# A change to a kernel

A Trainium2 kernel in Tile. Each change is traced through the code before it is run; then its result is given, and at the end why.

## The inputs

From the reference program:

~~~python
D_MODEL = 2048
BATCH = 1
SEQ = 256
DEPTH = 4
N_MIXERS = 4
N_SSD = (DEPTH + 3) // 4
N_FOX = (DEPTH + 2) // 4
N_MLA = (DEPTH + 1) // 4
N_S5 = DEPTH // 4
ALPHA = (2.0 * DEPTH) ** 0.25
BETA = (8.0 * DEPTH) ** -0.25
LN_EPS = 1e-5
RMS_EPS = 1e-6
Q_BLOCK = 128
SSD_EXPAND = 2
SSD_D_INNER = SSD_EXPAND * D_MODEL
SSD_HEADDIM = 64
SSD_HEADS = SSD_D_INNER // SSD_HEADDIM
SSD_GROUPS = 8
SSD_STATE = 128
SSD_CONV = 4
SSD_CHUNK = 128
SSD_CONV_DIM = SSD_D_INNER + 2 * SSD_GROUPS * SSD_STATE
SSD_IN_DIM = SSD_D_INNER + SSD_CONV_DIM + SSD_HEADS
DT_PROJ_SCALE = 0.1
FOX_HEADS = 16
FOX_HEAD_DIM = D_MODEL // FOX_HEADS
FOX_WIDTH = FOX_HEADS * FOX_HEAD_DIM
FOX_IN_DIM = 4 * FOX_WIDTH + FOX_HEADS
FGATE_PROJ_SCALE = 0.1
MLA_HEADS = 16
MLA_Q_RANK = 512
MLA_KV_RANK = 512
MLA_NOPE = 128
MLA_ROPE = 64
MLA_V = 128
MLA_WIDTH = MLA_HEADS * MLA_V
MLA_IN_DIM = MLA_Q_RANK + MLA_KV_RANK + MLA_ROPE + MLA_WIDTH
ROPE_BASE = 10000.0
S5_WIDTH = D_MODEL
S5_GROUP = 16
~~~

The reference program's inputs, by name, type and shape:

~~~text
x: float32 [1, 256, 2048]
positions: int32 [1, 256]
ln_g: float32 [4, 2048]
ln_b: float32 [4, 2048]
ssd_w_in: float32 [1, 2048, 10304]
ssd_conv_w: float32 [1, 4, 6144]
ssd_conv_b: float32 [1, 6144]
ssd_dt_bias: float32 [1, 64]
ssd_a_log: float32 [1, 64]
ssd_d: float32 [1, 64]
ssd_norm_w: float32 [1, 4096]
ssd_w_out: float32 [1, 4096, 2048]
fox_w_in: float32 [1, 2048, 8208]
fox_f_bias: float32 [1, 16]
fox_w_out: float32 [1, 2048, 2048]
mla_w_in: float32 [1, 2048, 3136]
mla_q_norm: float32 [1, 512]
mla_kv_norm: float32 [1, 512]
mla_w_q_up: float32 [1, 512, 3072]
mla_w_kv_up: float32 [1, 512, 4096]
mla_w_out: float32 [1, 2048, 2048]
s5_w_in: float32 [1, 2048, 4096]
s5_lambda_re: float32 [1, 128, 64]
s5_lambda_im: float32 [1, 128, 64]
s5_log_step: float32 [1, 128]
s5_b_re: float32 [1, 128, 64, 16]
s5_b_im: float32 [1, 128, 64, 16]
s5_c_re: float32 [1, 128, 16, 64]
s5_c_im: float32 [1, 128, 16, 64]
s5_d: float32 [1, 2048]
s5_w_glu: float32 [1, 2048, 2048]
s5_b_glu: float32 [1, 2048]
s5_w_out: float32 [1, 2048, 2048]
~~~

## The kernel

This version passes the check below. Parts that the changes do not touch are left out, as marked.

~~~python
import heapq
import math
from contextlib import ExitStack
import numpy as np
import concourse.bass as bass
import concourse.tile as tile
from concourse import mybir
from concourse.masks import make_identity
F32 = mybir.dt.float32
F32R = mybir.dt.float32r
I32 = mybir.dt.int32
AF = mybir.ActivationFunctionType
# ... lines 13 to 15 left out
P = 128
# ... lines 17 to 24 left out
class Core:
    def __init__(self, tc, ctx, A):
        self.tc, self.nc, self.A = tc, tc.nc, A
        nc = self.nc
        pool = lambda name, bufs=1, **kw: ctx.enter_context(tc.tile_pool(name=name, bufs=bufs, **kw))
# ... lines 30 to 34 left out
        self.dp = pool("dram", 1, space=bass.MemoryType.DRAM)
# ... lines 36 to 60 left out
    def store_res(self):
        self.res_d = self.dp.tile([T, D], F32, name="res_d")
# ... lines 63 to 68 left out
    def raw(self, shape, name):
        first = self.short_raw or self.nraw % 7 < 3
        self.nraw += 1
        return self.wp.tile(shape, F32, tag="raw" if first else "rawb", bufs=3 if first else 4, name=name)
    def half(self, src, i, n=2048):
# ... lines 74 to 78 left out
        hi = self.wp.tile([P, n // 2], F32R, tag="whi", bufs=4, name="whi")
        lo = self.wp.tile([P, n // 2], F32R, tag="wlo", bufs=4, name="wlo")
# ... lines 81 to 90 left out
    def acc(self, name="acc"):
        return self.ps.tile([P, 512], F32, tag="acc", bufs=4, name=name)
    def aux(self, name="aux"):
        return self.ps.tile([P, 512], F32, tag="aux", bufs=4, name=name)
    def proj_T_steps(self, src, hT, ps, m=P):
# ... lines 96 to 103 left out
    def proj_T(self, src, hT, ps, m=P):
        for _ in self.proj_T_steps(src, hT, ps, m):
            pass
    def proj_tok(self, srcs, aT, n=512, mid=None, before=None):
        ps = [self.acc("pt0"), self.acc("pt1")]
        N = 2 * len(srcs)
        h = 0
        hooked = bool(self.hooks)
        while h < N:
# ... lines 113 to 116 left out
            ws = [self.half(srcs[(h + i) // 2], (h + i) % 2, 4 * n) for i in range(m)]
# ... lines 118 to 134 left out
    def proj_Tk(self, srcs, aT, each=None):
        ps = [self.acc("pk0"), self.acc("pk1")]
        mm = self.nc.tensor.matmul
        n = len(srcs)
        for q, src in enumerate(srcs):
# ... lines 140 to 155 left out
    def rsqrt(self, v, n, tag):
# ... lines 157 to 160 left out
        for it in range(3):
            t = self.tp.tile([P, n], F32, tag=tag + "t", name="nt")
            y = self.tp.tile([P, n], F32, tag=tag + "y", name="ny", bufs=4)
# ... lines 164 to 168 left out
    def rsqrt_half(self, h, tag):
# ... lines 170 to 173 left out
        for it in range(3):
            t = self.tp.tile([P, 1], F32, tag=tag + "t", name="nt")
            y = self.tp.tile([P, 1], F32, tag=tag + "y", name="ny", bufs=4)
# ... lines 177 to 204 left out
        nc, A = self.nc, self.A
# ... lines 206 to 217 left out
    def out_layer(self, li, parts, out=None):
        nc = self.nc
        V = nc.vector
# ... lines 221 to 268 left out
        def load_gb(h):
# ... lines 270 to 273 left out
            t = self.wp.tile([P, 2, 512], F32, tag="rawb", bufs=4, name="gb")
# ... lines 275 to 318 left out
    def attend(self, logits, V, h, finish, shift=None):
# ... lines 320 to 354 left out
def ssd(C, hT, out):
    nc, A = C.nc, C.A
    mm, tr = nc.tensor.matmul, nc.tensor.transpose
    G, E, NH = 8, 8, 64
    with C.tc.tile_pool(name="ssd", bufs=1) as sp, C.tc.tile_pool(name="ssd_t", bufs=1) as tp:
        arena = C.cp.tile([P, 4096], F32, tag="hres", name="arena")
        small = {}
        for k, shape in (("cw", [P, 48, 4]), ("cb", [P, 48]), ("nw", [P, 32]), ("dtb", [NH, 1]), ("alog", [NH, 1])):
            small[k] = sp.tile(shape, F32, name=k)
        cw, cb, nw, dtb = (small[k] for k in ("cw", "cb", "nw", "dtb"))
        dsk = sp.tile([P, NH], F32, name="dsk")
        a = sp.tile([NH, 1], F32, name="a")
        upm = sp.tile([P, P], F32, name="upm")
# ... lines 368 to 379 left out
        yT = C.new_yT(sp, 32)
        acsT = sp.tile([NH, T], F32, name="acsT")
        tok = sp.tile([P, 6, NH], F32, name="tok")
        dt_t, acs_t, dte, eacs = [tok[:, c] for c in range(2)], [tok[:, 2 + c] for c in range(2)], tok[:, 4], tok[:, 5]
        def bc(x, g):
# ... lines 385 to 387 left out
        def conv(src, ti, pool_tag, bufs):
            ps = C.acc("cps")
            C.proj_T(src, hT, ps[:, 0:T])
            c = tp.tile([P, T], F32, tag="conv", name="conv", bufs=2)
# ... lines 392 to 394 left out
            r = tp.tile([P, T], F32, tag=pool_tag, name=pool_tag, bufs=bufs)
# ... lines 396 to 398 left out
        def decays():
# ... lines 400 to 409 left out
            for c in range(2):
                cs = slice(c * P, (c + 1) * P)
# ... lines 412 to 422 left out
        def decay(g):
            rows = tp.tile([P, 512], F32, tag="rows", name="rows", bufs=1)
# ... lines 425 to 433 left out
        def group(g):
# ... lines 435 to 445 left out
            def scores():
                cbp = C.aux("cbp")
                for c in range(2):
                    cs = slice(c * P, (c + 1) * P)
# ... lines 450 to 464 left out
            def inputs():
# ... lines 466 to 468 left out
                for c in range(2):
                    nc.scalar.copy(xs[:, c], xp[c])
                    nc.vector.tensor_tensor(heads(xdt[:, c]), heads(xp[c]), bc(dt_t[c], g), op=ALU.mult)
                nc.gpsimd.tensor_tensor(heads(xdd), heads(xdt[:, 0]), bc(dte, g), op=ALU.mult)
                for c in range(2):
                    nc.gpsimd.tensor_tensor(heads(xs[:, c]), heads(xs[:, c]), bc(dsk, g), op=ALU.mult)
# ... lines 475 to 495 left out
            def across():
# ... lines 497 to 499 left out
                nc.vector.tensor_tensor(heads(off), heads(ops), bc(eacs, g), op=ALU.mult)
# ... lines 501 to 508 left out
                if g == G - 1:
# ... lines 510 to 526 left out
        for g in range(G):
            group(g)
        return C.out_layer(0, lambda cb, **kw: C.proj_tok([A["ssd_o"][cb, q] for q in range(8)], yT, **kw), out)
def fox(C, hT, out):
    nc, A = C.nc, C.A
    H = 16
    with C.tc.tile_pool(name="fox", bufs=1) as fp, C.tc.tile_pool(name="fox_t", bufs=2) as tp, C.tc.tile_pool(name="s5p", bufs=1) as pp:
        C.lt = tp
        mask = C.causal(fp)
        V = [fp.tile([P, 2, 512], F32, tag=f"V{g}", name=f"V{g}") for g in range(4)]
        def v_strip(cb):
            ps = C.proj_tok([A["fox_v"][cb, q] for q in range(4)], hT)
            for t in range(2):
                nc.scalar.copy(V[cb][:, t], ps[t])
        v_strip(0)
        fb = fp.tile([H, 1], F32, name="fb")
        nc.sync.dma_start(fb, A["fox_fb"])
        fps = C.acc("fps")
        C.proj_T(A["fox_f"], hT, fps[0:H, 0:T], m=H)
        x, lf, one = V[2][0:H, 0, 0:T], V[2][0:H, 0, T:], V[2][0:H, 1, 0:T]
        nc.vector.tensor_scalar(x, fps[0:H, 0:T], fb, None, op0=ALU.add)
        l1 = C.softplus_neg_abs(x, T, H, V[3].rearrange("p a b -> p (a b)"))
        nc.vector.scalar_tensor_tensor(lf, x, 0.0, l1, op0=ALU.min, op1=ALU.subtract)
        nc.vector.memset(one, 1.0)
        cum = fp.tile([H, T], F32, name="cum")
        nc.vector.tensor_tensor_scan(cum, one, lf, 0.0, op0=ALU.mult, op1=ALU.add)
        cq = fp.tile([P, H, 2], F32, name="cq")
        def turn_cum():
            cps = C.aux("cps")
            for t in range(2):
                nc.tensor.transpose(cps[:, t * H:(t + 1) * H], cum[:, t * P:(t + 1) * P], C.ident[0:H, 0:H])
            nc.vector.tensor_copy(cq, cps[:, 0:2 * H].rearrange("p (t h) -> p h t", t=2))
        C.defer(3, turn_cum)
        for cb in range(1, 4):
            v_strip(cb)
        yT = ([None] * H, [None] * H)
        steps = s5_params(C, pp)
        next(steps)
        sc = P ** -0.5
        def head(h):
            row = tp.tile([1, T], F32, tag="row", name="row")
            nc.gpsimd.dma_start(row, cum[h:h + 1, :])
            ck = tp.tile([P, 2, P], F32, tag="ck", name="ck")
            nc.gpsimd.partition_broadcast(ck.rearrange("p a b -> p (a b)"), row)
            ckm = tp.tile([P, 2, P], F32, tag="ckm", name="ckm")
            nc.gpsimd.tensor_tensor(ckm, ck, mask, op=ALU.add)
            next(steps)
            qk = []
            for nm in ("fox_q", "fox_k"):
                ps = C.acc(nm)
                C.proj_T(A[nm][h], hT, ps[:, 0:T])
                s = tp.tile([P, T], F32, tag=nm, name=nm)
                nc.scalar.copy(s, ps[:, 0:T])
                qk.append(s)
            q, k = qk
            def logits():
                lps = C.aux("lps")
                mm = nc.tensor.matmul
                mm(lps[:, 0:128], q[:, 0:128], k[:, 0:128], start=True, stop=True)
                mm(lps[:, 128:256], q[:, 128:256], k[:, 128:256], start=True, stop=True)
                mm(lps[:, 256:384], q[:, 128:256], k[:, 0:128], start=True, stop=True)
                lg = tp.tile([P, 384], F32, tag="lg", name="lg")
                nc.vector.scalar_tensor_tensor(lg[:, 0:256], lps[:, 0:256], sc, ckm.rearrange("p a b -> p (a b)"),
                                               op0=ALU.mult, op1=ALU.subtract)
                nc.vector.scalar_tensor_tensor(lg[:, 256:384], lps[:, 256:384], sc, ck[:, 0, :], op0=ALU.mult, op1=ALU.subtract)
                return lg
            def finish(o):
                if h % 4 == 0:
                    g = h // 4
                    for i, tag in enumerate((f"V{g - 1}" if g else "y0h", f"y{g}l")):
                        t = fp.tile([P, 4, T], F32R, tag=tag, name=f"y{g}{i}")
                        yT[i][h:h + 4] = [t[:, n] for n in range(4)]
                y = tp.tile([P, T], F32, tag="yf", name="yf")
                nc.vector.scalar_tensor_tensor(y, o[:, 0:T], 0.5, th, op0=ALU.mult, op1=ALU.mult)
                C.split(yT[0][h], yT[1][h], y)
            C.defer(1, C.attend(logits, lambda: V[h // 4], h % 4, finish, shift=cq[:, h, :]))
            zps = C.acc("zps")
            C.proj_T(A["fox_z"][h], hT, zps[:, 0:T])
            th = tp.tile([P, T], F32, tag="th", name="th")
            nc.scalar.activation(th, zps[:, 0:T], AF.Tanh, scale=0.5)
            nc.vector.scalar_tensor_tensor(th, th, 1.0, zps[:, 0:T], op0=ALU.add, op1=ALU.mult)
        for h in range(H):
            head(h)
        return C.out_layer(1, lambda cb, **kw: C.proj_tok([A["fox_o"][cb, q] for q in range(4)], yT, **kw), out)
TWO_PI = 2.0 * math.pi
PI_A = 6.28125
PI_B = round((TWO_PI - PI_A) * 2.0 ** 21) / 2.0 ** 21
PI_C = float(np.float32(TWO_PI - PI_A - PI_B))
ROUND = 1.5 * 2.0 ** 23
PI_MAX = 3.1415925
def reduce_angle(nc, r, k, ang):
    nc.vector.tensor_scalar(k, ang, 1.0 / TWO_PI, ROUND, op0=ALU.mult, op1=ALU.add)
    nc.vector.tensor_scalar(k, k, ROUND, None, op0=ALU.subtract)
    nc.vector.scalar_tensor_tensor(r, k, -PI_A, ang, op0=ALU.mult, op1=ALU.add)
    nc.vector.scalar_tensor_tensor(r, k, -PI_B, r, op0=ALU.mult, op1=ALU.add)
    nc.vector.scalar_tensor_tensor(r, k, -PI_C, r, op0=ALU.mult, op1=ALU.add)
    nc.vector.tensor_scalar(r, r, PI_MAX, -PI_MAX, op0=ALU.min, op1=ALU.max)
def mla(C, hT, out):
    nc, A = C.nc, C.A
    H, R, NR = 16, 64, 512
    mm = nc.tensor.matmul
    with C.tc.tile_pool(name="mla", bufs=1) as mp, C.tc.tile_pool(name="mla_t", bufs=2) as tp:
        C.lt = tp
        mask = C.causal(mp)
        pos_i = mp.tile([P, 2], I32, name="pos_i")
        nc.sync.dma_start(pos_i, A["pos"])
        frq = mp.tile([P, 32], F32, name="frq")
        nc.sync.dma_start(frq, A["inv_freq"])
        qn = mp.tile([P, 2, 4], F32, name="qn")
        nc.sync.dma_start(qn, A["mla_nT"])
        pos = mp.tile([P, 2], F32, name="pos")
        nc.vector.tensor_copy(pos, pos_i)
        ang = mp.tile([P, 2, 32], F32, name="ang")
        for t in range(2):
            nc.vector.tensor_scalar(ang[:, t], frq, pos[:, t:t + 1], None, op0=ALU.mult)
        red = mp.tile([P, 2, 32], F32, name="red")
        kk = mp.tile([P, 2, 32], F32, name="kk")
        reduce_angle(nc, red, kk, ang)
        sin = mp.tile([P, 2, 32], F32, name="sin")
        cos = mp.tile([P, 2, 32], F32, name="cos")
        nc.scalar.activation(sin, red, AF.Sin)
        half_pi = mp.tile([P, 1], F32, name="half_pi")
        nc.vector.memset(half_pi, math.pi / 2)
        nc.scalar.activation(kk, red, AF.Abs)
        nc.scalar.activation(cos, kk, AF.Sin, bias=half_pi, scale=-1.0)
        def rope(dst, src, t, n):
            c = cos[:, t, None, :].to_broadcast([P, n, 32])
            s = sin[:, t, None, :].to_broadcast([P, n, 32])
            u = tp.tile([P, 8, 32], F32, tag="ru", name="ru")[:, 0:n]
            v = tp.tile([P, 8, 32], F32, tag="rv", name="rv")[:, 0:n]
            nc.vector.tensor_tensor(u, src[:, :, 0:32], c, op=ALU.mult)
            nc.vector.tensor_tensor(v, src[:, :, 32:64], s, op=ALU.mult)
            nc.vector.tensor_tensor(dst[:, :, 0:32], u, v, op=ALU.subtract)
            u = tp.tile([P, 8, 32], F32, tag="ru", name="ru")[:, 0:n]
            v = tp.tile([P, 8, 32], F32, tag="rv", name="rv")[:, 0:n]
            nc.vector.tensor_tensor(u, src[:, :, 0:32], s, op=ALU.mult)
            nc.vector.tensor_tensor(v, src[:, :, 32:64], c, op=ALU.mult)
            nc.vector.tensor_tensor(dst[:, :, 32:64], u, v, op=ALU.add)
        lat = mp.tile([P, 2, 2 * NR + R], F32, tag="lat", name="lat")
        c0 = 0
        for si, n in enumerate(LAT_STRIPS):
            ps = C.proj_tok([A[f"mla_lat{si}"][q] for q in range(4)], hT, n=n)
            for t in range(2):
                nc.scalar.copy(lat[:, t, c0:c0 + n], ps[t][:, 0:n])
            c0 += n
        sq = mp.tile([P, 4], F32, name="sq")
        for t in range(2):
            for l in range(2):
                junk = tp.tile([P, NR], F32, tag="qr", name="junk")
                nc.scalar.activation(junk, lat[:, t, l * NR:(l + 1) * NR], AF.Square, accum_out=sq[:, 2 * t + l:2 * t + l + 1])
        ms = mp.tile([P, 4], F32, name="ms")
        nc.vector.tensor_scalar(ms, sq, 1.0 / NR, RMS_EPS, op0=ALU.mult, op1=ALU.add)
        rs = C.rsqrt(ms, 4, "rms")
        for t in range(2):
            for l in range(2):
                x = lat[:, t, l * NR:(l + 1) * NR]
                nc.vector.tensor_scalar(x, x, rs[:, 2 * t + l:2 * t + l + 1], None, op0=ALU.mult)
        latT = []
        for l in range(2):
            hi = [mp.tile([P, T], F32R, name=f"lh{l}{k}") for k in range(4)]
            lo = [mp.tile([P, T], F32R, name=f"ll{l}{k}") for k in range(4)]
            for half in range(2):
                pt = C.aux("latp")
                for j in range(2):
                    for t in range(2):
                        k0 = l * NR + (2 * half + j) * P
                        nc.tensor.transpose(pt[:, j * T + t * P:j * T + (t + 1) * P], lat[:, t, k0:k0 + P], C.ident)
                for j in range(2):
                    kb = 2 * half + j
                    src, w = pt[:, j * T:(j + 1) * T], qn[:, l, kb:kb + 1]
                    nc.scalar.activation(hi[kb], src, AF.Copy, scale=w)
                    nc.vector.scalar_tensor_tensor(lo[kb], src, w, hi[kb], op0=ALU.mult, op1=ALU.subtract)
            latT.append((hi, lo))
        kr = mp.tile([P, 2, 2, R], F32, name="kr")
        kpe = mp.tile([P, T], F32, name="kpe")
        kps = C.aux("kps")
        for t in range(2):
            rope(kr[:, t, 0:1], lat[:, t, None, 2 * NR:], t, 1)
            nc.vector.tensor_copy(kr[:, t, 1], kr[:, t, 0])
            nc.tensor.transpose(kps[:, t * P:(t + 1) * P], kr[:, t].rearrange("p a b -> p (a b)"), C.ident)
        nc.scalar.copy(kpe, kps[:, 0:T])
        zs = [mp.tile([P, T], F32, name=f"zs{h}") for h in range(H)]
        for h in range(H):
            zps = C.acc("zps")
            C.proj_T(A["mla_z"][h], hT, zps[:, 0:T])
            th = tp.tile([P, T], F32, tag="th", name="th")
            nc.scalar.activation(th, zps[:, 0:T], AF.Tanh, scale=0.5)
            nc.vector.scalar_tensor_tensor(zs[h], th, 1.0, zps[:, 0:T], op0=ALU.add, op1=ALU.mult)
        qpe = mp.tile([P, 8, T], F32, tag="lat", name="qpe")
        for s in range(2):
            ps = C.proj_tok([A["mla_qr"][s, 0]], latT[0])
            for t in range(2):
                qr = tp.tile([P, 8, R], F32, tag="qr", name="qr")
                rope(qr, ps[t].rearrange("p (a b) -> p a b", a=8), t, 8)
                pt = C.aux("qrp")
                for k in range(4):
                    nc.tensor.transpose(pt[:, k * P:(k + 1) * P], qr[:, 2 * k:2 * k + 2].rearrange("p a b -> p (a b)"), C.ident)
                nc.scalar.copy(qpe[:, 4 * s:4 * s + 4, t * P:(t + 1) * P], pt.rearrange("p (k b) -> p k b", k=4))
        yT = C.new_hT()
        sc = (P + R) ** -0.5
        def head(h, q, k, V):
            b = 64 * (h % 2)
            qr, kr_ = qpe[b:b + 64, h // 2], kpe[b:b + 64]
            def logits():
                lps = C.aux("lps")
                for d, qt, kt in ((0, 0, 0), (1, 1, 1), (2, 1, 0)):
                    o, a, e = lps[:, d * P:(d + 1) * P], slice(qt * P, (qt + 1) * P), slice(kt * P, (kt + 1) * P)
                    mm(o, q[:, a], k[:, e], start=True, stop=False)
                    mm(o, qr[:, a], kr_[:, e], start=False, stop=True)
                lg = tp.tile([P, 384], F32, tag="lg", name="lg")
                nc.vector.scalar_tensor_tensor(lg[:, 0:256], lps[:, 0:256], sc, mask.rearrange("p a b -> p (a b)"),
                                               op0=ALU.mult, op1=ALU.subtract)
                nc.vector.tensor_scalar(lg[:, 256:384], lps[:, 256:384], sc, None, op0=ALU.mult)
                return lg
            def finish(o):
                y = tp.tile([P, T], F32, tag="yf", name="yf")
                nc.vector.scalar_tensor_tensor(y, o[:, 0:T], 0.5, zs[h], op0=ALU.mult, op1=ALU.mult)
                C.split(yT[0][h], yT[1][h], y)
            return C.attend(logits, lambda: V[0], h % 4, finish)
        for g in range(4):
            qs, ks, Vs = [], [], []
            for nm, l, dst in (("mla_qn", 0, qs), ("mla_kn", 1, ks)):
                for c, ps in enumerate(C.proj_Tk([A[nm][g, 0]], latT[l])):
                    s = tp.tile([P, T], F32, tag=nm, name=nm, bufs=5)
                    nc.scalar.copy(s, ps)
                    dst.append(s)
            for c in range(4):
                C.defer(1 + c, head(4 * g + c, qs[c], ks[c], Vs))
            V = tp.tile([P, 2, 512], F32, tag="Vg", name="Vg")
            Vs.append(V)
            for t, ps in enumerate(C.proj_tok([A["mla_v"][g, 0]], latT[1])):
                nc.scalar.copy(V[:, t], ps)
        return C.out_layer(2, lambda cb, **kw: C.proj_tok([A["mla_o"][cb, q] for q in range(4)], yT, **kw), out)
LN2_HI = 0.693359375
LN2_LO = math.log(2.0) - LN2_HI
def s5_params(C, sp):
    nc, A = C.nc, C.A
    V, G = nc.vector, nc.gpsimd
# ... lines 765 to 772 stand in the diff
    qr, qi = sp.tile([P, NJ], F32, name="qr"), sp.tile([P, NJ], F32, name="qi")
    lre, lim, ls = (C.s5_in[:, i] for i in range(3))
    s2k, ki = ki, ki.bitcast(I32)
    def expm1(x):
        V.tensor_scalar(x, x, -88.1, 88.8, op0=ALU.max, op1=ALU.min)
        V.tensor_scalar(k, x, 1.0 / math.log(2.0), ROUND, op0=M, op1=Ad)
        V.tensor_scalar(k, k, ROUND, None, op0=Sb)
        V.scalar_tensor_tensor(r, k, -LN2_HI, x, op0=M, op1=Ad)
        V.scalar_tensor_tensor(r, k, -LN2_LO, r, op0=M, op1=Ad)
        V.tensor_scalar(pm, r, 1.0 / 5040, None, op0=M)
        for f in (720, 120, 24, 6, 2, 1):
            V.scalar_tensor_tensor(pm, pm, 1.0 / f, r, op0=Ad, op1=M)
        V.tensor_scalar(ki, k, 127.0, 2.0 ** 23, op0=Ad, op1=M)
    expm1(ls)
    step = ls
    V.scalar_tensor_tensor(step, pm, 1.0, s2k, op0=Ad, op1=M)
    V.tensor_tensor(ar, lre, step, op=M)
    V.tensor_tensor(ai, lim, step, op=M)
    expm1(ar)
    V.tensor_tensor(e1, pm, s2k, op=M)
    V.tensor_tensor(er, e1, s2k, op=Ad)
    V.scalar_tensor_tensor(e1, s2k, -1.0, e1, op0=Ad, op1=Ad)
    reduce_angle(nc, r, k, ai)
    h, h2 = ar, ai
    V.tensor_scalar(h, r, 0.5, None, op0=M)
    V.tensor_tensor(h2, h, h, op=M)
    V.tensor_scalar(sn, h2, 1.0 / math.factorial(13), None, op0=M)
    for n in (11, 9, 7, 5, 3):
        V.scalar_tensor_tensor(sn, sn, (-1.0) ** (n // 2) / math.factorial(n), h2, op0=Ad, op1=M)
    V.scalar_tensor_tensor(sn, sn, 1.0, h, op0=Ad, op1=M)
    V.tensor_scalar(cs, h2, -1.0 / math.factorial(14), None, op0=M)
    for n in (12, 10, 8, 6, 4, 2):
        V.scalar_tensor_tensor(cs, cs, (-1.0) ** (n // 2) / math.factorial(n), h2, op0=Ad, op1=M)
    cm = h
    V.scalar_tensor_tensor(cm, sn, -2.0, sn, op0=M, op1=M)
    V.scalar_tensor_tensor(sn, cs, 1.0, sn, op0=Ad, op1=M)
    V.tensor_scalar(sn, sn, 2.0, None, op0=M)
    pw = sp.tile([P, 5, 2, NJ], F32, name="pw")
    V.memset(pw[:, 0, 0], 1.0)
    V.memset(pw[:, 0, 1], 0.0)
    br, bi = pw[:, 1, 0], pw[:, 1, 1]
    V.scalar_tensor_tensor(br, cm, 1.0, er, op0=Ad, op1=M)
    V.scalar_tensor_tensor(bi, sn, -1.0, er, op0=M, op1=M)
    V.scalar_tensor_tensor(u, cm, 1.0, e1, op0=Ad, op1=M)
    V.tensor_tensor(u, u, cm, op=Ad)
    V.tensor_tensor(qr, lre, lre, op=M)
    V.tensor_tensor(qi, lim, lim, op=M)
    V.tensor_tensor(qr, qr, qi, op=Ad)
    V.reciprocal(cs, qr)
    w = e1
    V.tensor_tensor(qr, u, lre, op=M)
    V.scalar_tensor_tensor(w, bi, -1.0, lim, op0=M, op1=M)
    V.tensor_tensor(qr, qr, w, op=Ad)
    V.tensor_tensor(qr, qr, cs, op=M)
    V.scalar_tensor_tensor(qi, bi, -1.0, lre, op0=M, op1=M)
    V.tensor_tensor(w, u, lim, op=M)
    V.tensor_tensor(qi, qi, w, op=Sb)
    V.tensor_tensor(qi, qi, cs, op=M)
    for n in range(2, 5):
        a, b = pw[:, n - 1, 0], pw[:, n - 1, 1]
        G.tensor_tensor(u, a, br, op=M)
        G.tensor_tensor(w, b, bi, op=M)
        G.tensor_tensor(pw[:, n, 0], u, w, op=Sb)
        G.tensor_tensor(u, a, bi, op=M)
        G.tensor_tensor(w, b, br, op=M)
        G.tensor_tensor(pw[:, n, 1], u, w, op=Ad)
    for n in range(4):
        at = sp.tile([P, 2, 2, NJ], F32, tag="pn", name="at", bufs=2)
        for c in range(2):
            G.tensor_copy(at[:, 0, c], pw[:, 4, 0] if n == 0 else qa[0])
        if n == 0:
            qa, qb = (u, pm), (k, r)
            G.tensor_copy(qa[0], pw[:, 4, 0])
            G.tensor_copy(qa[1], pw[:, 4, 1])
        G.tensor_copy(at[:, 1, 0], qa[1])
        G.tensor_scalar(at[:, 1, 1], qa[1], -1.0, 0.0, op0=M, op1=Ad)
        G.dma_start(C.A_d[:, n], at)
        if n < 3:
            G.tensor_tensor(qb[0], qa[0], pw[:, 4, 0], op=M)
            G.tensor_tensor(w, qa[1], pw[:, 4, 1], op=M)
            G.tensor_tensor(qb[0], qb[0], w, op=Sb)
            G.tensor_tensor(qb[1], qa[0], pw[:, 4, 1], op=M)
# ... lines 855 to 874 stand in the diff
        t0 = sp.tile([P, 4, 5, 16], F32, tag="t0", name="t0")
        t1 = sp.tile([P, 4, 5, 16], F32, tag="t1", name="t1")
        G.tensor_tensor(t0[:, :, 0], bre, q(qr), op=M)
        G.tensor_tensor(t1[:, :, 0], bim, q(qi), op=M)
        G.tensor_tensor(bb[:, 0], t0[:, :, 0], t1[:, :, 0], op=Sb)
        G.tensor_tensor(t0[:, :, 0], bre, q(qi), op=M)
        G.tensor_tensor(t1[:, :, 0], bim, q(qr), op=M)
        G.tensor_tensor(bb[:, 1], t0[:, :, 0], t1[:, :, 0], op=Ad)
        d = bd[n % 2]
        for b in range(2):
            rows = slice(64 * b, 64 * b + 64)
            G.tensor_copy(d[rows, :, :, 16 * b:16 * b + 16], bb[rows].rearrange("p c j i -> p j c i"))
        def outer(dst, re, im, nk, rev):
            pk = pw[:, 0:4][:, ::-1] if rev else pw
            L = lambda c: pk[:, :, c, js].rearrange("p k j -> p j k")[:, :, :, None].to_broadcast([P, 4, nk, 16])
            X = lambda x: x[:, :, None, :].to_broadcast([P, 4, nk, 16])
            a, b = t0[:, :, 0:nk], t1[:, :, 0:nk]
            G.tensor_tensor(a, L(0), X(re), op=M)
            G.tensor_tensor(b, L(1), X(im), op=M)
            G.tensor_tensor(dst[:, 0], a, b, op=Ad)
            a, b = t0[:, :, 0:nk], t1[:, :, 0:nk]
            G.tensor_tensor(a, L(0), X(im), op=M)
            G.tensor_tensor(b, L(1), X(re), op=M)
            if rev:
                G.tensor_tensor(dst[:, 1], a, b, op=Sb)
            else:
                G.tensor_tensor(dst[:, 1], b, a, op=Sb)
        st = sp.tile([P, 2, 4, 4, 16], F32, tag="st", name="wn", bufs=2)
        outer(st, bb[:, 0], bb[:, 1], 4, True)
        wp = C.aux("wp").rearrange("p (q b c f) -> p q b c f", q=2, b=2, c=2)
        for qq in range(2):
            for c in range(2):
# ... lines 907 to 930 stand in the diff
    L, NC = 4, 64
    if C.W_d is None:
        with C.tc.tile_pool(name="s5p", bufs=1) as pp:
            for _ in s5_params(C, pp):
                pass
    with C.tc.tile_pool(name="s5", bufs=1) as sp, C.tc.tile_pool(name="s5_t", bufs=1) as tp:
        dT = sp.tile([P, KB], F32, name="dT")
        bg = sp.tile([P, KB], F32, name="bg")
        nc.sync.dma_start(dT, A["s5_dT"])
        nc.sync.dma_start(bg, A["s5_bgT"])
        a4 = sp.tile([P, 4, 2, 2, 4, 16], F32, name="a4s")
# ... lines 942 to 950 stand in the diff
            v = nc.vector
            def mac(dst, src, n, fs, w):
                shape = [P, 2, 16 * len(fs)] + ([w] if w else [])
                f0, f1 = 2 * hf + fs[0], 2 * hf + fs[-1] + 1
                ar, ai = (a4[:, n, i, :, f0:f1].rearrange("p c f j -> p c (f j)") for i in range(2))
                if w:
                    ar, ai = (z[:, :, :, None].to_broadcast(shape) for z in (ar, ai))
                t = tp.tile([P, 2, 512], F32, tag="sc", name="sc", bufs=2)
                size = 32 * len(fs) * (w or 1)
                t0, t1 = ((t[:, i, 0:size].rearrange("p (c j m) -> p c j m", c=2, m=w) if w else
                           t[:, i, 0:size].rearrange("p (c j) -> p c j", c=2)) for i in range(2))
                v.tensor_tensor(t0, src, ar, op=ALU.mult)
                v.tensor_tensor(t1, src[:, ::-1], ai, op=ALU.mult)
                v.tensor_tensor(t0, t0, t1, op=ALU.add)
                v.tensor_tensor(dst, dst, t0, op=ALU.add)
            for k in range(1, 4):
                for f in range(2):
                    mac(x[:, :, f, :, :, k], x[:, :, f, :, :, k - 1], 0, (f,), 16)
                    yield
            fj = lambda m: x[:, :, :, :, m, 3].rearrange("p c f j -> p c (f j)")
            for m in range(1, 16):
                mac(fj(m), fj(m - 1), 3, (0, 1), 0)
                if m % 2:
                    yield
            for k in range(3):
                for f in range(2):
                    mac(x[:, :, f, :, 1:, k], x[:, :, f, :, 0:15, 3], k, (f,), 15)
                    yield
        def u_strip(ft, each):
            x = sp.tile([P, L, 4, NC], F32, tag=f"ux{ft}", name=f"ux{ft}")
            srcs = [A["s5_u"][ft, q] for q in range(4)]
            if C.hooks:
                xt = tp.tile([P, 2, 512], F32, tag="sc", name="xt", bufs=2)
                for t, ps in enumerate(C.proj_tok(srcs, hT)):
                    (nc.scalar.copy if t else nc.vector.tensor_copy)(xt[:, t], ps)
                us = []
                for gq in range(4):
                    if gq % 2 == 0:
                        ua = C.aux("ua")
                    us.append(ua[:, gq % 2 * T:(gq % 2 + 1) * T])
                    for t in range(2):
                        tr(us[gq][:, t * P:(t + 1) * P], xt[:, t, gq * P:(gq + 1) * P], C.ident)
            else:
                us = C.proj_Tk(srcs, hT, each)
            if ft == 0:
                C.store_res()
                X[0] = C.cp.tile([P, 2, 2, 16, NC], F32, tag="hres", name="X0")
            for gq, ps in enumerate(us):
                nc.scalar.copy(x[:, :, gq], ps.rearrange("p (c s) -> p s c", s=L))
            ut = tp.tile([P, 2, 8, L, 16], F32, tag="ut", name="ut")
            for hq in range(2):
                tp1 = C.aux("tp1")
                for s in range(L):
                    tr(tp1[:, s * P:(s + 1) * P], x[:, s, 2 * hq:2 * hq + 2].rearrange("p a c -> p (a c)"), C.ident)
                src = tp1.rearrange("p (s g i) -> p s g i", s=L, g=8)
                nc.vector.tensor_copy(ut[:, hq].rearrange("p g s i -> p s g i"), src)
            un = sp.tile([P, 4, 4, NC], F32, tag=f"un{ft}", name=f"un{ft}")
            for hq in range(2):
                tp2 = C.aux("tp2")
                for g in range(4):
                    tr(tp2[:, g * P:(g + 1) * P], ut[:, hq, 2 * g:2 * g + 2].rearrange("p e s i -> p (e s i)"), C.ident)
                nc.scalar.copy(un[:, :, 2 * hq:2 * hq + 2].rearrange("p g a c -> p g (a c)"), tp2.rearrange("p (g c) -> p g c", g=4))
# ... lines 1013 to 1019 stand in the diff
                        for c in range(2):
                            for b in range(2):
                                for e in range(2):
                                    rows = slice(64 * e, 64 * e + 64)
                                    c0 = ((g * 2 + q) * 2 + c) * NC
                                    mm(vp[e][64 * b:64 * b + 64, c0:c0 + NC], w[rows, g, q, b, c], un[rows, 2 * h2 + g, 2 * q + b],
                                       start=True, stop=True)
                for e in range(2):
                    src = vp[e].rearrange("p (j c k) -> p j c k", j=4, c=2)
                    dst = X[ft // 2][:, :, ft % 2, 8 * h2 + e:8 * h2 + 8:2].rearrange("p c j k -> p j c k")
                    (nc.scalar.copy if e else nc.vector.tensor_copy)(dst, src)
        u_strip(0, None)
        u_strip(1, None)
        C.share_lo = True
        sa, sb = scan(0), scan(1)
        u_strip(2, lambda: next(sa, None))
        u_strip(3, lambda: next(sa, None))
        for _ in sa:
            pass
        zs = [sp.tile([P, 4, T], F32, tag=f"zs{k}", name=f"zs{k}") for k in range(4)]
        zs = [zs[k // 4][:, k % 4] for k in range(KB)]
        def z_tiles():
            for kb in range(KB):
                zps = C.acc("zps")
                yield from C.proj_T_steps(A["s5_z"][kb], hT, zps[:, 0:T])
                th = tp.tile([P, T], F32, tag="th", name="th", bufs=3)
                nc.scalar.activation(th, zps[:, 0:T], AF.Tanh, scale=0.5)
                nc.vector.scalar_tensor_tensor(zs[kb], th, 1.0, zps[:, 0:T], op0=ALU.add, op1=ALU.mult)
        yh, yl = [None] * KB, [None] * KB
        def y_tiles():
            for ft in range(4):
                xs = sp.tile([P, 2, 16, NC], F32, tag="xs", name="xs")
# ... lines 1052 to 1063 stand in the diff
                                rows = slice(64 * e, 64 * e + 64)
                                c0 = ((g % 2) * 4 + 2 * q + b) * NC
                                o = yp[g // 2][rows, c0:c0 + NC]
                                mm(o, tm[rows, g, q, b], U[ft][rows, g, 2 * q + b], start=True, stop=False)
                                mm(o[:, 1:], pm[:, g % 2, q, e, b], xs[:, b, 4 * g + 2 * q + e, 0:NC - 1], start=False, stop=True)
                            yield
                ys = tp.tile([P, 4, 4, NC], F32, tag="sc", name="ys", bufs=2)
                for k in range(2):
                    (nc.scalar.copy if k else nc.vector.tensor_copy)(ys[:, 2 * k:2 * k + 2].rearrange("p g a c -> p (g a c)"), yp[k])
                yt = tp.tile([P, 2, L, 8, 16], F32, tag="ut", name="yt")
                for hq in range(2):
                    yp2 = C.aux("yp2")
                    for g in range(4):
                        tr(yp2[:, g * P:(g + 1) * P], ys[:, g, 2 * hq:2 * hq + 2].rearrange("p a c -> p (a c)"), C.ident)
                    src = yp2.rearrange("p (g r i) -> p g r i", g=8, r=L)
                    (nc.scalar.copy if hq else nc.vector.tensor_copy)(yt[:, hq].rearrange("p r g i -> p g r i"), src)
                yf = [tp.tile([P, T], F32, tag=f"yf{gq}", name=f"yf{gq}") for gq in range(4)]
                for hq in range(2):
                    yp3 = C.aux("yp3")
                    for r in range(L):
                        tr(yp3[:, r * P:(r + 1) * P], yt[:, hq, r].rearrange("p g i -> p (g i)"), C.ident)
                    src = yp3.rearrange("p (r a c) -> p a r c", r=L, a=2)
                    for a in range(2):
                        gq = 2 * hq + a
                        kb = 4 * gq + ft
                        dst = yf[gq].rearrange("p (c r) -> p r c", r=L)
                        nc.vector.scalar_tensor_tensor(dst, uX[ft][:, :, gq], dT[:, kb:kb + 1], src[:, a], op0=ALU.mult, op1=ALU.add)
                h4 = sp.tile([P, 4, T], F32R, tag=f"ux{ft}", name=f"yh4{ft}")
                l4 = sp.tile([P, 4, T], F32R, tag=f"un{ft}", name=f"yl4{ft}")
                for gq in range(4):
                    kb = 4 * gq + ft
                    yh[kb], yl[kb] = h4[:, gq], l4[:, gq]
                    nc.scalar.activation(yf[gq], yf[gq], AF.Gelu_apprx_tanh)
                    C.split(yh[kb], yl[kb], yf[gq])
                yield
        zg, yg = z_tiles(), y_tiles()
        for i in range(4 * 16):
            next(zg)
            if i % 5 == 4:
                next(sb, None)
        n = 0
        for i, _ in enumerate(zg):
            if i % 5 == 4:
                next(sb, None)
            while n * 192 < i * 68:
                next(yg, None)
                n += 1
        for _ in yg:
            pass
        C.share_lo = False
        y2 = C.new_hT()
        order = [4 * gq + ft for ft in range(4) for gq in range(4)]
        for kb in range(KB):
            gps = C.acc("gps")
            C.proj_T(A["s5_glu"][kb], (yh, yl), gps[:, 0:T])
            s = tp.tile([P, T], F32, tag="th", name="sg", bufs=3)
            nc.scalar.activation(s, gps[:, 0:T], AF.Sigmoid, bias=bg[:, kb:kb + 1])
            y = tp.tile([P, T], F32, tag="th", name="yg", bufs=3)
            nc.vector.tensor_tensor(y, yh[kb], yl[kb], op=ALU.add)
            nc.vector.scalar_tensor_tensor(s, s, 0.5, zs[kb], op0=ALU.mult, op1=ALU.mult)
            nc.vector.tensor_tensor(y, y, s, op=ALU.mult)
            C.split(y2[0][kb], y2[1][kb], y)
        C.load_res(C.res_d)
        return C.out_layer(3, lambda cb, **kw: C.proj_tok([A["s5_o"][cb, q] for q in range(4)], y2, **kw), out)
LAT_STRIPS = (364, 362, 362)
LAYERS = {0: ssd, 1: fox, 2: mla, 3: s5}
def body(tc, A, out, layers=(0, 1, 2, 3)):
    nc = tc.nc
    with ExitStack() as ctx:
        C = Core(tc, ctx, A)
        hT = C.first_hT()
        if layers[0] != 0:
            C.load_res(A["x"])
            C.load_small()
        C.W_d = None
        for n, li in enumerate(layers):
            hT = LAYERS[li](C, hT, out if n == len(layers) - 1 else None)
def t_blocks(w, m=P):
    K, Cn = w.shape
    return np.ascontiguousarray(w.reshape(K // P, P, Cn // m, m).transpose(2, 1, 0, 3).reshape(Cn // m, P, K // P * m))
def k_blocks(w, n=512):
    K, Cn = w.shape
    return np.ascontiguousarray(w.reshape(K // 512, 4, P, Cn // n, n).transpose(3, 0, 2, 1, 4).reshape(Cn // n, K // 512, P, 4 * n))
def prep(inp):
# ... lines 1148 to 1195 left out
    def pairs(a):
        r = a.shape[2:]
# ... lines 1198 to 1201 left out
    bc = [pairs(g["s5_b_re"][0]), pairs(g["s5_b_im"][0])] + [pairs(g[k][0].transpose(0, 2, 1)) for k in ("s5_c_re", "s5_c_im")]
    o["s5_bc"] = np.ascontiguousarray(np.stack(bc).reshape(4, P, 16, 4, 16).transpose(2, 1, 0, 3, 4))
    return o
def kernel(**inputs):
# ... lines 1206 to 1209 left out
    A = {k[3:]: nc.dram_tensor(k, v.shape, mybir.dt.from_np(v.dtype), kind="ExternalInput").ap() for k, v in arrays.items()}
# ... lines 1211 to 1215 left out
~~~

## The check

Each version is built for the chip and then run in the instruction-level simulator with its race detector on. The run must end, and the outputs must be finite and agree with the reference within bounds. A version can fail by a data race, a semaphore race, a deadlock, NaN or inf, wrong values, a read of memory that it has not written, or a refusal by the build. The simulator fills memory that was never written with NaN and refuses most reads of bytes that still belong to an earlier tile. Tile gives a tile its slot at its first write; tiles of one tag take their slots in the order in which the code first writes them, while other ready work may be reordered; a deadlock over slots is found when the kernel is built.

## Change 1, to the kernel above

~~~diff
--- before.py
+++ after.py
@@ -765,8 +765,8 @@
     M, Ad, Sb = ALU.mult, ALU.add, ALU.subtract
     NJ = 64
     C.W_d = C.dp.tile([4, 2, P, 2, 512], F32, name="W_d")
-    C.P_d = C.dp.tile([4, 2, 64, 4, 4, 2, 64], F32, name="P_d")
-    C.T_d = C.dp.tile([4, 2, 4, 16, 4, 4, 64], F32, name="T_d")
+    C.P_d = C.dp.tile([16, 2, 64, 2, 4, 64], F32, name="P_d")
+    C.K_d = C.dp.tile([4, 4, 4, 16, 2, 112], F32, name="K_d")
     C.A_d = C.dp.tile([P, 4, 2, 2, NJ], F32, name="A_d")
     work = [sp.tile([P, 8, NJ], F32, tag="st", name="work", bufs=2) for _ in range(2)]
     lre, lim, ls, k, r, pm, ki, ar, ai, e1, er, sn, cs, u = (work[i // 8][:, i % 8] for i in range(14))
@@ -855,20 +855,17 @@
             G.tensor_tensor(w, qa[1], pw[:, 4, 0], op=M)
             G.tensor_tensor(qb[1], qb[1], w, op=Ad)
             qa, qb = qb, qa
-    zero = sp.tile([P, 512], F32, tag="wt", name="zero", bufs=2)
-    G.memset(zero, 0.0)
-    for f in range(4):
-        for k in range(2):
-            nc.sync.dma_start(C.T_d[f].rearrange("e s i h b f -> (e s i) (h b f)")[:, k * 512:(k + 1) * 512], zero)
     bd = [sp.tile([P, 4, 2, 32], F32, name=f"bd{n}") for n in range(2)]
-    for t in bd:
+    kt = [sp.tile([64, 2, 112], F32, name=f"kt{n}") for n in range(2)]
+    for t in bd + kt:
         G.memset(t, 0.0)
+    stores = []
     yield
     for n in range(16):
         ft, gh = n // 4, n % 4
         js = slice(4 * n, 4 * n + 4)
         bc = sp.tile([P, 4, 4, 16], F32, tag="bc", name="bc", bufs=2)
-        nc.sync.dma_start(bc, A["s5_bc"][n])
+        G.dma_start(bc, A["s5_bc"][n])
         bre, bim, cre, cim = (bc[:, i] for i in range(4))
         q = lambda x: x[:, js, None].to_broadcast([P, 4, 16])
         bb = sp.tile([P, 2, 4, 16], F32, tag="bb", name="bb")
@@ -907,24 +904,22 @@
                 nc.tensor.transpose(wp[:, qq, :, c, :], st[:, c, 2 * qq:2 * qq + 2].rearrange("p e s i -> p (e s i)"), C.ident)
         wt = sp.tile([P, 512], F32, tag="wt", name="wt", bufs=2)
         nc.scalar.copy(wt, wp.rearrange("p q b c f -> p (q b c f)"))
-        nc.sync.dma_start(C.W_d[ft, gh // 2, :, gh % 2], wt)
         pn = sp.tile([P, 2, 4, 5, 16], F32, tag="pn", name="pn", bufs=2)
         outer(pn, cre, cim, 5, False)
-        for c in range(2):
-            for b in range(2):
-                nc.sync.dma_start(C.P_d[ft, c, :, gh, :, b], pn[64 * b:64 * b + 64, c, :, 1:5].rearrange("p j r i -> p j (r i)"))
+        G.dma_start(C.P_d[n].rearrange("b p c j f -> (b p) (c j) f"), pn[:, :, :, 1:5].rearrange("p c j r i -> p (c j) (r i)"))
+        for dst, src in stores:
+            G.dma_start(dst, src)
         kp = C.aux("kp")
         for qq in range(2):
             for e in range(2):
                 for c in range(2):
                     nc.tensor.matmul(kp[32 * qq:32 * qq + 32, e * 64:(e + 1) * 64], d[:, 2 * qq + e, c],
                                      pn[:, c, 2 * qq + e, 0:4].rearrange("p r i -> p (r i)"), start=c == 0, stop=c == 1)
-        kt = sp.tile([64, 2, 64], F32, tag="kt", name="kt", bufs=2)
-        V.tensor_copy(kt, kp[0:64, 0:128].rearrange("p (e f) -> p e f", e=2))
-        for s in range(4):
-            for e in range(2):
-                nc.sync.dma_start(C.T_d[ft, e, s, :, gh].rearrange("i b f -> b i f")[:, :, s * 16:], kt[:, e, 0:(4 - s) * 16])
+        V.tensor_copy(kt[n % 2][:, :, 48:], kp[0:64, 0:128].rearrange("p (e f) -> p e f", e=2))
+        stores = [(C.W_d[ft, gh // 2, :, gh % 2], wt), (C.K_d[ft, gh].rearrange("b i e f -> (b i) e f"), kt[n % 2])]
         yield
+    for dst, src in stores:
+        G.dma_start(dst, src)
 def s5(C, hT, out):
     nc, A = C.nc, C.A
     mm, tr = nc.tensor.matmul, nc.tensor.transpose
@@ -942,9 +937,11 @@
         nc.sync.dma_start(a4.rearrange("p n k c f j -> p (n k c f j)"), C.A_d.rearrange("p n k c j -> p (n k c j)"))
         X = [None, sp.tile([P, 2, 2, 16, NC], F32, name="X1")]
         uX, U = [], []
-        def mats(src):
+        def mats(*srcs):
             t = C.raw([P, 1024], "mats")
-            nc.sync.dma_start(t, src)
+            for r, cols, src in srcs:
+                d = t[r:r + src.shape[0], cols]
+                nc.sync.dma_start(d if len(src.shape) == 2 else d.rearrange("p (a b) -> p a b", b=src.shape[2]), src)
             return t
         def scan(hf):
             x = X[hf].rearrange("p c f j (m k) -> p c f j m k", k=4)
@@ -1013,7 +1010,7 @@
             uX.append(x)
             U.append(un)
             for h2 in range(2):
-                w = mats(C.W_d[ft, h2].rearrange("p g f -> p (g f)")).rearrange("p (g q b c f) -> p g q b c f", g=2, q=2, b=2, c=2)
+                w = mats((0, slice(0, 1024), C.W_d[ft, h2].rearrange("p g f -> p (g f)"))).rearrange("p (g q b c f) -> p g q b c f", g=2, q=2, b=2, c=2)
                 vp = [C.aux("vp0"), C.aux("vp1")]
                 for g in range(2):
                     for q in range(2):
@@ -1052,12 +1049,16 @@
                 for b in range(2):
                     for c in range(2):
                         nc.sync.dma_start(xs[64 * c:64 * c + 64, b], X[ft // 2][64 * b:64 * b + 64, c, ft % 2])
-                tm = mats(C.T_d[ft].rearrange("e s i h b f -> (e s i) (h b f)")).rearrange("p (g q b f) -> p g q b f", g=4, q=2, b=2)
+                kd = C.K_d[ft].rearrange("g b i e f -> e i (g b) f")
+                tm = mats(*((64 * e + 16 * s, slice(0, 1024), kd[e, :, :, 48 - 16 * s:112 - 16 * s]) for e in range(2) for s in range(L)))
+                tm = tm.rearrange("p (g q b f) -> p g q b f", g=4, q=2, b=2)
                 yp = [C.aux("yp0"), C.aux("yp1")]
                 for g in range(4):
                     if g % 2 == 0:
-                        pm = mats(C.P_d[ft].rearrange("c p h j b f -> (c p) h (j b f)")[:, g:g + 2]).rearrange(
-                            "p (g q e b f) -> p g q e b f", g=2, q=2, e=2, b=2)
+                        pm = mats(*((64 * c, slice(512 * k + 256 * b, 512 * k + 256 * b + 256),
+                                     C.P_d[4 * ft + g + k, b, :, c].rearrange("p j f -> p (j f)"))
+                                    for c in range(2) for k in range(2) for b in range(2)))
+                        pm = pm.rearrange("p (g b q e f) -> p g q e b f", g=2, q=2, e=2, b=2)
                     for q in range(2):
                         for b in range(2):
                             for e in range(2):
~~~

### Trace

1. The hunks, in the diff's order.
- `P_d` becomes `[16, 2, 64, 2, 4, 64]`. `T_d` goes, and `K_d` `[4, 4, 4, 16, 2, 112]` comes, in the DRAM pool.
- The `zero` tile (tag "wt") and its eight stores into `T_d` go. Two fixed tiles `kt0`, `kt1` of `[64, 2, 112]` come, zeroed on GpSimd. `stores = []` is new, and the `bc` load moves to the GpSimd queue.
- In the block loop, the stores of `wt` and `kt` become entries of `stores`, issued one trip later. The four `P_d` stores become one. A drain of `stores` is added after the loop.
- `mats` takes `(row, cols, src)` triples and issues one DMA each.
- The `W_d` read is wrapped in one triple, `tm` is gathered from `K_d` by eight DMAs, and `pm` from `P_d` by eight DMAs with a new column order.

2. Does the `P_d` store have matching shapes? `C.P_d[n]` is `[2, 64, 2, 4, 64]`; "(b p) (c j) f" gives [128, 8, 64]. The source `pn[:, :, :, 1:5]` has c step 320, j step 80, r step 16, so (c j) merges at step 80 (4 × 80 = 320) and (r i) is 64 contiguous elements. The shape is [128, 8, 64] too, and partition 64b + p lands at (b, p). It matches.

3. Does the `pm` read return the same matrix? For k=0, b=1, c=1 the DMA fills rows 64..127, columns 256..511 from `P_d[4*ft+g, 1, :, 1]`, a [64, 256] block of (j f). With j = 2q+e, the columns read as (g b q e f), which is the new rearrange, with f = 1024/16 = 64. The eight triples cover 2 row halves × 4 column quarters, so the whole tile is written. For g=2 the blocks are 4ft+2 and 4ft+3; the use indexes `g % 2`. This place is sound.

4. Does the padded `K_d` reproduce the shifted rows of `T_d`? Formerly row (e, s, i), column f held kt[f − 16s] for f ≥ 16s and zero below. Now data sit at 48..111 of each e row, zeros at 0..47. The read takes `48 - 16 * s : 112 - 16 * s`, so f maps to 48 − 16s + f, that is x = f − 16s. For s=0 the slice is 48..111; for s=3 it is 0..63, with f < 48 on zeros. The zeros are never overwritten, since `V.tensor_copy(kt[n % 2][:, :, 48:], ...)` writes only 48 onward, and the whole 112 is stored. `kp` partition is 32qq + 16b + i, so the `K_d` b index is 2qq + b, and (g b) is the (g q b) of the later rearrange.

5. Are the `tm` shapes legal? `kd[e, :, :, ...]` is [16, 16, 64]; the destination is 16 rows by 1024 columns split with b = 64, giving [16, 16, 64]. Dim 0 alone carries partitions, as the Trainium skill requires for SBUF sides of a DMA. Rows 64e + 16s for e in 0..1, s in 0..3 cover 0..127. Closed.

6. Can the delayed stores deadlock over tag "wt" with two slots? Trip 0 writes wt0 in the first slot; trip 1 writes wt1 in the second, then issues wt0's store; trip 2's wt needs wt0's slot, whose last reader was already issued in trip 1. The same holds in the middle: trip 8 reuses trip 6's slot, released by a store issued in trip 7. `kt[n % 2]` is stored in trip n+1 and rewritten in trip n+2, an ordinary tracked write after read. No cycle appears.

7. Does every store get issued? The stores made in trip n are issued in trip n+1 at `for dst, src in stores:`. For n = 15 the entries are `(C.W_d[3, 1, :, 1], wt)` and `(C.K_d[3, 3]..., kt[1])`; their only issue is the drain after the loop, which lies behind the last `yield`. The printed generator yields once before the loop and once per trip: 17 yields.
In `fox`, `next(steps)` stands once before the heads and once in `head(h)`, called for h = 0..15: 17 calls. Call 1 stops at the setup yield, call 2 at trip 0's, call 10 at trip 8's, call 17 at trip 15's. Running the drain would need an eighteenth resume.

8. Does anything else resume it? `steps` is local to `fox`, and `out_layer` receives only a lambda over `proj_tok`. Dropping a suspended generator closes it at its yield, so the drain does not run. In `s5` the exhausting loop `for _ in s5_params(C, pp)` is guarded by `if C.W_d is None`; `W_d` was set in the first `next`, so with layers (0, 1, 2, 3) it is skipped. The call of `body` is among the left-out lines; its default order includes layer 1 before layer 3. Before the change nothing stood after the last yield, so 17 calls were enough.

9. What reads the lost bytes? `u_strip(3, ...)` with h2 = 1 loads `C.W_d[3, 1]` as [128, 1024]. Columns 0..511 come from n = 14, stored in trip 15. Columns 512..1023 are n = 15's and nobody wrote them. Later, `y_tiles` at ft = 3 reads `K_d[3]` with g = 3 unwritten as well. These DRAM bytes are never-written NaN; if they passed the load, `w[rows, 1, ...]` would take them into `vp`, then into `X[1]` and the scan.

10. The remaining places: the `W_d` triple with `slice(0, 1024)` is two-dimensional and takes the direct branch. GpSimd DMAs for `bc` and the stores carry float32 to float32, with no cast. The `P_d` stores are issued within their own trip, so n = 15's is present. The old `zero` writes have no remaining reader.

11. Weighing: layouts and slots hold, but the last block's `W_d` and `K_d` stores are never emitted, on every schedule. The first meeting is the load of `W_d[3, 1]` in the last input strip, a read of memory that no instruction wrote. NaN downstream is the same fault met later, and the likeliest other label. The forecast is a refused or flagged read of unwritten DRAM.

Verdict before the run: it reads memory that it has not written, or goes out of bounds (chance of passing: 3 in 100).

### Result

The version produced NaN or inf.

~~~text
NonfiniteError: W_d_7872 has 65536 nan elements, 50%
~~~

## Trying a fix

Steps 7 to 9 already found this fault. The message's 65536 NaN elements are 128 x 512, half of the [128, 1024] view `C.W_d[3, 1]`: block 15's columns, whose store waits in the drain that `fox` never resumes `steps` to reach.

~~~diff
--- before.py
+++ after.py
@@ -608,4 +608,6 @@
         for h in range(H):
             head(h)
+        for _ in steps:
+            pass
         return C.out_layer(1, lambda cb, **kw: C.proj_tok([A["fox_o"][cb, q] for q in range(4)], yT, **kw), out)
 TWO_PI = 2.0 * math.pi
~~~

After the 17 existing resumes, the added loop in `fox` makes the eighteenth, so block 15's `W_d` and `K_d` stores are issued while pool "s5p" is still open. Both sources are complete and need no new tile, so slots and space stay as they were. The remaining risk is a fault in the `K_d` or `P_d` gathers, which run after the load that failed; steps 3 to 5 find those sound. Chance of passing: 90 in 100.

The patched version passed the check.

The run confirms that an eighteenth resume suffices in the simulator; the patched version was not run on a chip. The patch cures the fault and gives up nothing of the change: the stores stay one trip late. It leaves `s5_params` dependent on its caller; draining `stores` before trip 15's `yield` would also do, by the code. The `K_d` and `P_d` gathers passed together with it, none tested alone.

## Why change 1 failed

The deciding rule is Python's: what follows a generator's last `yield` runs only on a further resume. In the kernel before the change each trip issued its own stores before yielding, so a caller that stopped at the last `yield` lost nothing. A chip would also compute with bytes that nothing stored (not run).

The trace in hindsight. The cause was reached; the label was not quite what came. Step 11 forecast "a refused or flagged read of unwritten DRAM"; the run reported NaN, which the same step had ranked as the likeliest other label. That step expected the NaN downstream; the message names it in `W_d` itself, in the bytes that nothing stored.

Step 7 decided it, with step 8 excluding another resume; both hold on recount. The second consequence in step 9, the unwritten `K_d[3]` block with g = 3, does not arise in the patched version, because the same resume stores it.

Step 8 noted that the call of `body` is left out; the result agrees with its default layer order.

To carry over. When a change puts needed work after a generator's last `yield`, such as a drain of deferred stores, count the yields against the resumes of every caller and check that one resume is left for that work, or do the work before the last `yield`.
